# A change to a kernel

A Trainium2 kernel in Tile. Each change is traced through the code before it is run; then its result is given, and at the end why.

## The inputs

From the reference program:

~~~python
D_MODEL = 1024
BATCH = 1
SEQ = 128
DEPTH = 2
DEC_BATCH = 1
DEC_SEQ = 256
PAST_LEN = 128
GRID_W = 64
N_EVEN = (DEPTH + 1) // 2
N_ODD = DEPTH // 2
MLA_HEADS = 8
Q_LORA = 384
KV_LORA = 256
QK_NOPE = 64
QK_ROPE = 32
V_HEAD = 64
CONV_CH = 512
CONV_W = 31
CONV_PAD = CONV_W // 2
GQA_HEADS = 16
GQA_KV_HEADS = 4
GQA_HEAD_DIM = 64
D_FF = 2816
MACARON = 0.5
N_MOD = 9
Q_BLOCK = 128
ROPE_BASE = 10000.0
EPS = 1e-6
IN_A = Q_LORA + KV_LORA + QK_ROPE + 2 * CONV_CH
MIX_A = MLA_HEADS * V_HEAD + CONV_CH
IN_C = (GQA_HEADS + 2 * GQA_KV_HEADS) * GQA_HEAD_DIM
MIX_C = GQA_HEADS * GQA_HEAD_DIM
kernel_name = 'hybrid_mla_conformer_gqa_diffusion_step'
~~~

The reference program's inputs, by name, type and shape:

~~~text
x_prompt: float32 [1, 128, 1024]
x_sample: float32 [1, 256, 1024]
cache_mla_ckv: float32 [1, 1, 128, 256]
cache_mla_krope: float32 [1, 1, 128, 32]
cache_gqa_k: float32 [1, 1, 128, 4, 64]
cache_gqa_v: float32 [1, 1, 128, 4, 64]
c: float32 [1, 1024]
c_ctx: float32 [1024]
g_ff1: float32 [2, 1024]
w_ff1_in: float32 [2, 1024, 5632]
w_ff1_out: float32 [2, 2816, 1024]
g_mix: float32 [2, 1024]
g_ff2: float32 [2, 1024]
w_ff2_in: float32 [2, 1024, 5632]
w_ff2_out: float32 [2, 2816, 1024]
w_mod: float32 [2, 1024, 9216]
b_mod: float32 [2, 9216]
w_in_a: float32 [1, 1024, 1696]
g_q_lora: float32 [1, 384]
w_q_up: float32 [1, 384, 768]
g_kv_lora: float32 [1, 256]
w_kv_up: float32 [1, 256, 1024]
w_dw: float32 [1, 31, 512]
b_dw: float32 [1, 512]
g_conv_ln: float32 [1, 512]
b_conv_ln: float32 [1, 512]
w_out_a: float32 [1, 1024, 1024]
w_in_c: float32 [1, 1024, 1536]
g_q_head: float32 [1, 64]
g_k_head: float32 [1, 64]
w_out_c: float32 [1, 1024, 1024]
g_final: float32 [1024]
~~~

## The kernel

This version passes the check below. Parts that the changes do not touch are left out, as marked.

~~~python
from collections import deque
import concourse.bass as bass
import concourse.tile as tile
from concourse import mybir
F32 = mybir.dt.float32
F32R = mybir.dt.float32r
BF16 = mybir.dt.bfloat16
I32 = mybir.dt.int32
AF = mybir.ActivationFunctionType
ALU = mybir.AluOpType
AX = mybir.AxisListType
PSUM = bass.MemoryType.PSUM
P = 128
D = 1024
ND = D // P
DFF = 2816
NF = DFF // P
NH = NF // 2
T = 384
TL = 256
TC = T - TL
TB = T + 2
UN = 2048
HW = 448
EPS = 1e-6
SEG = ((0, TL, 0), (TL, T, 1))
NRAW, NRAWM = 3, 2
PB = (4, 2, 2)
LEAD = "m0 m1 u00 x0 m2 u10 m3 u20 x1 u01 m4 m5 m6 u11 x2 m7 x3 u21"
DVD = (5,)
WORK = ("e0 m0 c0 m1 k0 i00 g0 q1 l00 e1 k1 q0 g1 a0 e2 c1 h0 a1 m2 z1 h1 j0 e3 i10 j1 f00 k2 l10 c2 g2 m3 c3 a2 f10 "
        "i20 f01 h2 l20 f11 k3 i01 j2 g3 q3 f20 l01 q2 f02 a3 z2 h3 m4 z3 j3 f21 k4 m5 f12 g4 f22 m6 i11 f03 k6 q5 "
        "f13 a4 q4 a5 h4 l11 g6 f23 h5 j4 m7 q7 j5 q6 f04 a6 i21 z4 f14 h6 z5 l21 f05 k7 g7 j6 f24 z6 f15 a7 z7 h7 "
        "f25 j7 r f06 f16 f26 t f07 f17 f27")
F0 = 5
LATE = 400
ORD = (0, 1, 4, 5, 2, 6, 3)
BG1, BG2 = 9, 9
V_GF1, V_GMIX, V_GF2, V_GFIN, V_BMOD, V_C = 0, 16, 32, 48, 56, 200
V_GQL, V_GKVL, V_BDW, V_GLN, V_BLN, V_WDW, V_GQH, V_GKH = 216, 219, 221, 225, 229, 233, 357, 358
NV = 359
K_ID, K_ONE, K_HSEL, K_COL, K_GSUM = 0, 128, 256, 288, 289
NK = 291
SH1, SC1, G1, SHM, SCM, GM, SH2, SC2, G2 = range(9)
SWAP8 = [(i // 16) * 16 + (i % 16 + 8) % 16 for i in range(32)]
SWAP16 = [(i + 16) % 32 for i in range(32)]
def pair_col(i, k):
    return (k // 4 * 8 + i * 4 + k % 4) * P
class Step:
    def __init__(self, ap=None, cols=0, split=True, mm=None, post=None, ring="raw", add=False):
        self.ap, self.cols, self.split, self.mm, self.post, self.ring = ap, cols, split, mm, post, ring
        self.add = add
        self.raw = self.buf = None
        self.parts = []
    def w(self, c, n=P):
        for c0, c1, hi, lo in self.parts:
            if c0 <= c < c1:
                return hi[:, c - c0:c - c0 + n], lo[:, c - c0:c - c0 + n]
class Trunk:
    def __init__(self, nc, tc, a):
        self.nc, self.tc, self.a = nc, tc, a
        self.mods = {}
        self.sq = {}
        self.later = []
        self.mid = []
        self.bg = []
    def run(self):
        nc, tc, a = self.nc, self.tc, self.a
        with tc.tile_pool(name="const", bufs=1) as const, \
                tc.tile_pool(name="raw", bufs=NRAW) as rawp, \
                tc.tile_pool(name="split", bufs=4) as splitp, \
                tc.tile_pool(name="tmp", bufs=2) as tmp, \
                tc.tile_pool(name="pmm", bufs=PB[0], space=PSUM) as pmm, \
                tc.tile_pool(name="ptr", bufs=PB[1], space=PSUM) as ptr, \
                tc.tile_pool(name="pax", bufs=PB[2], space=PSUM) as pax:
            self.const, self.rawp, self.splitp, self.tmp = const, rawp, splitp, tmp
            self.pmm, self.ptr, self.pax = pmm, ptr, pax
            self.body()
    def ps_mm(self):
        return self.pmm.tile([P, 512], F32, tag="mm", name="ps_mm")
    def ps_tr(self):
        return self.ptr.tile([P, 512], F32, tag="tr", name="ps_tr")
    def ps_ax(self):
        return self.pax.tile([P, 512], F32, tag="ax", name="ps_ax")
    def tb(self, tag, cols=T, bufs=None, dt=F32):
        return self.tmp.tile([P, cols], dt, tag=tag, name=tag, bufs=bufs)
    def setup(self):
        nc, a, const = self.nc, self.a, self.const
        c = lambda shape, name, dt=F32: const.tile(shape, dt, tag=name, name=name)
# ... lines 90 to 103 left out
    def pad(self, cols):
        self.nc.gpsimd.memset(self.const.tile([P, cols], F32, tag=f"pad{cols}", name="pad"), 0.0)
    def take_h(self, dt):
        return [self.const.tile([P, ND, HW], dt, tag=n, name=n) for n in ("Hh", "Hl")]
    def load_e(self):
        self.eb = self.ffnp.tile([P, 2, D], F32, tag="eb", name="eb")
        self.nc.sync.dma_start(out=self.eb, in_=self.a["cc"].unsqueeze(0).to_broadcast([P, 2, D]))
        self.nc.scalar.activation(self.eb, self.eb, AF.Silu)
    def v(self, off, n=1):
        return self.vec[:, off:off + n]
    def split_half(self, s, h):
        self.split_hi(s, h)
        self.split_lo(s, h)
    def split_hi(self, s, h):
        half = UN // 2 if s.cols in (UN, UN // 2) else (s.cols // P + 1) // 2 * P
        c0, c1 = ((0, half), (half, s.cols))[h]
        if c0 == c1:
            return
        if s.buf:
            hi, lo = (b[:, c0:c1] for b in s.buf)
        else:
            hi, lo = (self.splitp.tile([P, UN // 2], F32R, tag=t, name="w" + t)[:, :c1 - c0] for t in ("hi", "lo"))
        self.nc.scalar.copy(hi, s.raw[:, c0:c1])
        s.parts.append((c0, c1, hi, lo))
    def split_lo(self, s, h):
        if h == len(s.parts):
            return
        c0, c1, hi, lo = s.parts[h]
        raw = s.raw[:, c0:c1]
        if s.add:
            self.nc.scalar.activation(lo, raw, AF.Copy, scale=-1.0)
            self.nc.gpsimd.dma_start(out=lo.bitcast(F32), in_=raw, accum_op=ALU.add)
        else:
            self.nc.vector.tensor_tensor(out=lo, in0=raw, in1=hi.bitcast(F32), op=ALU.subtract)
    def stream(self, steps):
        depth = {"raw": NRAW, "rawm": NRAWM}
        rest = {r: deque(s for s in steps if s.ap is not None and s.ring == r and s.raw is None)
                for r in depth}
        out = {r: deque() for r in depth}
        def load():
            def one(s):
                if len(out[s.ring]) == depth[s.ring]:
                    return False
                pool = self.rawp if s.ring == "raw" else self.ffnp
                s.raw = pool.tile([P, UN], F32, tag=s.ring, name=s.ring, bufs=depth[s.ring])
                self.nc.sync.dma_start(out=s.raw[:, :s.cols], in_=s.ap)
                out[s.ring].append(s)
                return True
            for r in ("raw", "rawm"):
                if r == "rawm" and i + 4 < mod1:
# ... lines 154 to 156 left out
        i = 0
        mod1 = min([k for k, s in enumerate(steps) if s.ring == "rawm"], default=0)
        load()
        done_split = {id(s) for s in steps if s.parts}
        def split(s):
            for h in range(2):
                self.split_half(s, h)
            done_split.add(id(s))
        consumed = set()
        def retire():
            for q in out.values():
                while q and id(q[0]) in consumed:
                    q.popleft()
            load()
        prev = None
        for i, s in enumerate(steps):
            want = 0
            for x in steps[i:]:
                if x.ap is not None and x.split:
                    if id(x) not in done_split:
                        if x.raw is None:
                            break
                        split(x)
                        consumed.add(id(x))
                        retire()
                    want += 1
                    if want == 2:
                        break
            if prev is not None and prev.post:
                prev.post()
            if s.mm:
                s.mm(s)
            while self.mid:
                self.mid.pop(0)()
            if s.ap is not None and not s.split:
                consumed.add(id(s))
            retire()
# ... lines 194 to 196 left out
            prev = s
        if prev is not None and prev.post:
            prev.post()
        while self.later:
            due, self.later = self.later, []
            for f in due:
                f()
    def pop_mid(self):
        if self.mid:
            self.mid.pop(0)()
    def pop_bg(self, n):
        for _ in range(n):
            self.bg = [q for q in self.bg if q]
            if not self.bg:
                return
            q = self.bg.pop(0)
            q.popleft()()
            self.bg.insert(1, q)
    def mm3(self, out, hi, lo, rh, rl, start, stop):
        mm = self.nc.tensor.matmul
        mm(out, lhsT=lo, rhs=rh, start=start, stop=False)
        mm(out, lhsT=hi, rhs=rl, start=False, stop=False)
        mm(out, lhsT=hi, rhs=rh, start=False, stop=stop)
    def start(self, units):
        nc, tc = self.nc, self.tc
        m = self.const.tile([P, ND, 2, 2], F32, tag="mstart", name="mstart")
        for s, t in zip(units, ("Gh2", "Gl2", "Gh1")):
            s.raw = self.ffnp.tile([P, UN], F32, tag=t, name="first")
        units[2].buf = [self.ffnp.tile([P, UN], F32R, tag=t, name="w" + t) for t in ("Gh3", "Gl3")]
        self.epad = self.ffnp.tile([P, ND, 32], F32, tag="Gl1", name="epad")
# ... lines 227 to 231 left out
        self.eb = self.ffnp.tile([P, 2, D], F32, tag="eb", name="eb")
        def mod_room(d):
            if d in (1, 3, 6):
                return self.ffnp.tile([P, UN], F32, tag="rawm", name="rawm", bufs=NRAWM)
            return self.rawp.tile([P, UN], F32, tag="raw", name="raw", bufs=NRAW)
        def load(o):
            kind, i = o[0], int(o[1])
            if kind == "m":
                raws[i] = mod_room(i)
                nc.sync.dma_start(out=raws[i], in_=self.a["wm0"][i])
            elif kind == "x":
                nc.sync.dma_start(out=self.X[:, 2 * i:2 * i + 2], in_=self.a["x"][:, 2 * i:2 * i + 2])
            else:
                c = int(o[2]) * UN // 2
                nc.sync.dma_start(out=units[i].raw[:, c:c + UN // 2], in_=units[i].ap[:, c:c + UN // 2])
        def quarter(q):
            c, h = q // 2, q % 2
            ps = bank["e", q] = self.ps_tr()
            for j in range(4):
                nc.tensor.matmul(ps[:, j * P:j * P + P], rhs=self.ident, start=True, stop=True,
                                 lhsT=self.epad[:, 4 * h + j, c:c + 1].to_broadcast([P, P]))
        def spread(q):
            c, h = q // 2, q % 2
            (nc.vector.tensor_copy if h else nc.scalar.copy)(self.eb[:, c, 512 * h:512 * h + 512], bank["e", q])
        def mod(d):
            if d in DVD:
                self.rows(raws[d].rearrange("p (v k) -> p v k", v=2), m[:, d])
                return
            ps = bank[d] = self.ps_ax()
            for kk in range(2):
                for j in range(4):
                    k = 2 * j + kk
                    nc.tensor.matmul(ps[32 * j:32 * j + 32, 0:256], lhsT=self.epad[:, k, :],
                                     rhs=raws[d][:, k * 256:k * 256 + 256], start=(kk == 0), stop=(kk == 1),
                                     tile_position=(0, 32 * j))
        def keep(d):
            bank["g", d] = self.tb("g")[:, 0:256]
            nc.scalar.copy(bank["g", d], bank[d][:, 0:256])
        def turn(d):
            ps, sb = bank[d], bank["g", d]
            for h in range(2):
                nc.tensor.matmul(ps[:, 256 + 2 * h:258 + 2 * h], lhsT=sb[:, P * h:P * h + P],
                                 rhs=self.cst[:, K_GSUM:K_GSUM + 2], start=True, stop=True)
        def bias(d):
            src = m[:, d] if d in DVD else bank[d][:, 256:260].rearrange("p (v c) -> p v c", v=2)
            b = self.vec[:, V_BMOD:V_BMOD + 2 * ND].rearrange("p (v d) -> p d v", v=2)[:, d].unsqueeze(2)
            nc.vector.tensor_tensor(out=m[:, d], in0=src, in1=b.to_broadcast([P, 2, 2]), op=ALU.add)
            nc.vector.tensor_scalar(out=m[:, d, SC1], in0=m[:, d, SC1], scalar1=1.0,
                                    scalar2=self.v(V_GF1 + d), op0=ALU.add, op1=ALU.mult)
# ... lines 281 to 291 left out
    def mod_ve_steps(self, l, v):
        nc = self.nc
        st = {}
        def unit(u):
            def go(s):
                if self.eb is None:
                    self.load_e()
                if u == 0:
                    st["m"] = self.const.tile([P, ND, 2], F32, tag=f"mod{l}_{v}", name=f"mod{l}_{v}")
                raw = s.raw.rearrange("p (d k) -> p d k", d=2)
                with self.tc.high_priority(offset=-LATE):
                    self.rows(raw, st["m"][:, 2 * u:2 * u + 2])
            return go
        def post():
            m = st["m"]
            o = V_BMOD + (l * 9 + v) * ND
            nc.vector.tensor_tensor(out=m, in0=m, in1=self.vec[:, o:o + ND].unsqueeze(2).to_broadcast([P, ND, 2]),
                                    op=ALU.add)
            self.mod_finish(l, v, m)
        return [Step(self.a["wmt"][l, v, u], UN, False, unit(u), post if u == 3 else None, "rawm") for u in range(4)]
    def rows(self, raw, out):
        for i in range(2):
            for c in range(2):
                junk = raw[:, i] if c else self.ffnp.tile([P, D], BF16, tag="junk", name="junk")
                self.nc.vector.scalar_tensor_tensor(out=junk, in0=raw[:, i], scalar=1.0, in1=self.eb[:, c],
                                                    op0=ALU.mult, op1=ALU.mult, accum_out=out[:, i, c:c + 1])
    def mod_finish(self, l, v, m):
        nc = self.nc
        if v in (SC1, SCM, SC2):
            g = {SC1: V_GF1, SCM: V_GMIX, SC2: V_GF2}[v] + l * ND
            nc.vector.scalar_tensor_tensor(
                out=m, in0=m, scalar=1.0,
                in1=self.vec[:, g:g + ND].unsqueeze(2).to_broadcast([P, ND, 2]),
                op0=ALU.add, op1=ALU.mult)
        elif v in (G1, G2):
            nc.vector.tensor_scalar(out=m, in0=m, scalar1=0.5, scalar2=None, op0=ALU.mult)
        self.mods[l, v] = m
    def make_h(self, d, sh, gm):
        self.make_hi(d, sh, gm)
        self.make_lo(d, sh, gm)
    def make_hi(self, d, sh, gm):
        nc = self.nc
        nc.scalar.copy(self.Hh[:, d, T:TB], sh)
        for s0, s1, c in SEG:
            nc.scalar.activation(self.Hh[:, d, s0:s1], self.X[:, d, s0:s1], AF.Copy, scale=gm[:, c:c + 1])
    def make_lo(self, d, sh, gm):
        nc = self.nc
        nc.vector.tensor_tensor(out=self.Hl[:, d, T:TB], in0=sh, in1=self.Hh[:, d, T:TB].bitcast(F32),
                                op=ALU.subtract)
        for s0, s1, c in SEG:
            nc.vector.scalar_tensor_tensor(
                out=self.Hl[:, d, s0:s1], in0=self.X[:, d, s0:s1], scalar=gm[:, c:c + 1],
                in1=self.Hh[:, d, s0:s1].bitcast(F32), op0=ALU.mult, op1=ALU.subtract)
    def square(self, d):
        self.square_of(d)
        self.square_add(d)
    def square_of(self, d):
        sq = self.sq[d] = self.ssq if d == 0 else self.tb("sa")
        self.nc.scalar.activation(sq, self.X[:, d, :], AF.Square)
    def square_add(self, d):
        if d:
            self.nc.vector.tensor_tensor(out=self.ssq, in0=self.ssq, in1=self.sq.pop(d), op=ALU.add)
    def sum_rsqrt(self):
        ps = self.ps_ax()
        self.token_sums(ps, self.ssq)
        self.r3 = self.tb("r3", 3)
        self.rsqrt(self.r3, ps[:, 0:3], 1.0 / D)
    def token_sums(self, ps, sq):
        for t in range(3):
            self.nc.tensor.matmul(ps[:, t:t + 1], lhsT=sq[:, t * P:t * P + P], rhs=self.one, start=True, stop=True)
    def sum_spread(self):
        self.spread(self.R, self.r3)
    def sum_r(self, wide):
        if not wide:
            self.sum_rsqrt()
            self.sum_spread()
            return
        ps = self.ps_ax()
        self.nc.tensor.matmul(ps[:, :T], lhsT=self.ones, rhs=self.ssq, start=True, stop=True)
        self.rsqrt(self.R, ps[:, :T], 1.0, self.tb("t2"), self.tb("g"))
    def spread(self, out, r):
        ps = self.ps_ax()
        self.turn_rows(ps, r)
        if out is not None:
            self.nc.scalar.copy(out, ps[:, :T])
        return ps
    def turn_rows(self, ps, r):
        g = r.shape[1] // 3
        n = P // g
        for t in range(3):
            for i in range(g):
                col = r[:, g * t + i:g * t + i + 1].to_broadcast([P, n])
                if g == 1:
                    self.nc.tensor.transpose(ps[:, t * P:t * P + P], col, self.ident)
                else:
                    self.nc.tensor.matmul(ps[n * i:n * i + n, t * P:t * P + P], lhsT=col, rhs=self.ident,
                                          start=True, stop=True, tile_position=(0, n * i))
    def rsqrt(self, out, src, scale, v=None, w=None):
        ve = self.nc.vector
        if v is None:
            v, w = (self.tb(t, 24)[:, :src.shape[1]] for t in ("rsv", "rsw"))
        ve.tensor_scalar(out=v, in0=src, scalar1=scale, scalar2=EPS, op0=ALU.mult, op1=ALU.add)
        ve.tensor_scalar(out=out.bitcast(I32), in0=v.bitcast(I32), scalar1=-0.5, scalar2=float(0x5F3759DF),
                         op0=ALU.mult, op1=ALU.add)
        for _ in range(3):
            ve.tensor_tensor(out=w, in0=out, in1=out, op=ALU.mult)
            ve.scalar_tensor_tensor(out=w, in0=w, scalar=-0.5, in1=v, op0=ALU.mult, op1=ALU.mult)
            ve.scalar_tensor_tensor(out=out, in0=w, scalar=1.5, in1=out, op0=ALU.add, op1=ALU.mult)
    def resid(self, d, ps, gate, nxt):
        nc = self.nc
        for s0, s1, c in SEG:
            nc.vector.scalar_tensor_tensor(
                out=self.X[:, d, s0:s1], in0=ps[:, s0:s1], scalar=gate[:, d, c:c + 1],
                in1=self.X[:, d, s0:s1], op0=ALU.mult, op1=ALU.add)
        if nxt is not None:
            l, sh, sc = nxt
            self.make_h(d, self.mods[l, sh][:, d], self.mods[l, sc][:, d])
        self.square(d)
        if nxt is None:
            if d == 0:
                self.Xg = self.take_h(F32)[0]
            nc.scalar.activation(self.Xg[:, d, :T], self.X[:, d], AF.Copy, scale=self.v(V_GFIN + d))
        elif d == ND - 1:
            self.mid.append(lambda: self.sum_r((l, sh) != (0, SHM)))
    def ffn(self, l, which, fill_in, fill_out, nxt, first=False):
# ... lines 417 to 419 left out
        steps = []
        with self.tc.tile_pool(name=f"ffn{l}{which}", bufs=1, reuse_waits="tile") as fp:
            self.ffnp = fp
            self.eb = None
            G = {}
            def gated(f):
                i = (f + 2) // 6
                if i not in G:
                    G[i] = [fp.tile([P, 6 if i else 4, T], F32R, tag=f"{t}{i}", name=t) for t in ("Gh", "Gl")]
                return [g[:, f - max(0, 6 * i - 2)] for g in G[i]]
            def in_step(f):
                st = {}
                def upto(s, n):
                    if "p" not in st:
                        st["p"] = (self.ps_tr(), self.ps_tr()) if s.buf else (self.ps_mm(), self.ps_mm())
                        st["k"] = 0
                    for k in range(st["k"], n):
                        for i, p in enumerate(st["p"]):
                            self.mm3(p[:, :TB], *s.w(pair_col(i, k)), self.Hh[:, k, :TB], self.Hl[:, k, :TB],
                                     k == 0, k == ND - 1)
                        if k == 4:
                            self.pop_mid()
                    st["k"] = n
                def post():
                    pa, pb = st["p"]
                    ba = self.tb("ba", 2)
                    nc.vector.tensor_copy(ba, pa[:, T:TB])
                    ta = self.tb("ta")
                    nc.vector.tensor_tensor(out=ta, in0=pa[:, :T], in1=self.R, op=ALU.mult)
                    sa = self.tb("sa")
                    for s0, s1, c in SEG:
                        nc.scalar.activation(sa[:, s0:s1], ta[:, s0:s1], AF.Silu, bias=ba[:, c:c + 1])
                    bb = self.tb("bb", 2)
                    nc.vector.tensor_copy(bb, pb[:, T:TB])
                    t2 = self.tb("t2")
                    nc.vector.tensor_tensor(out=t2, in0=pb[:, :T], in1=self.R, op=ALU.mult)
                    g = self.tb("g")
                    for s0, s1, c in SEG:
                        nc.vector.scalar_tensor_tensor(
                            out=g[:, s0:s1], in0=t2[:, s0:s1], scalar=bb[:, c:c + 1], in1=sa[:, s0:s1],
                            op0=ALU.add, op1=ALU.mult)
                    self.split_to(*gated(f), g)
# ... lines 462 to 464 left out
            def out_step(d, h, st):
                def mm(s):
                    if h == 0:
                        st["p"] = self.ps_mm()
                    for k in range(NH):
                        f = h * NH + k
                        self.mm3(st["p"][:, :T], *s.w(k * P), *gated(f), f == 0, f == NF - 1)
                def post():
                    self.resid(d, st["p"], self.mods[gkey], nxt)
                return Step(wo[d, h], NH * P, True, mm, post if h else None)
# ... lines 475 to 497 left out
            self.stream(steps)
    def in_unit(self, ap, posts, get=None, before=None, after=None, add=False):
        st = {}
        def mm(s):
            if before:
                before()
            ps = [(get or self.ps_mm)() for _ in posts]
            st["p"] = ps
            for k in range(ND):
                for i, p in enumerate(ps):
                    self.mm3(p[:, :TB], *s.w(pair_col(i, k)), self.Hh[:, k, :TB], self.Hl[:, k, :TB],
                             k == 0, k == ND - 1)
                if k == 4:
                    self.pop_mid()
            if after:
                after()
        def post():
            for f, p in zip(posts, st["p"]):
                f(p)
        return Step(ap, UN, True, mm, post, add=add)
    def norm_in(self, ps, out):
        nc = self.nc
        b = self.tb("ba", 2)
        nc.vector.tensor_copy(b, ps[:, T:TB])
        t = self.tb("ta")
        nc.vector.tensor_tensor(out=t, in0=ps[:, :T], in1=self.R, op=ALU.mult)
        for s0, s1, c in SEG:
            nc.scalar.activation(out[:, s0:s1], t[:, s0:s1], AF.Identity, bias=b[:, c:c + 1])
    def split_to(self, hi, lo, src):
        self.nc.scalar.copy(hi, src)
        self.nc.vector.tensor_tensor(out=lo, in0=src, in1=hi.bitcast(F32), op=ALU.subtract)
    def rope(self, x, cos, sin, swap, out, tmp):
        nc = self.nc
        t = tmp.tile([P, TL], F32, tag="rp", name="rp", bufs=2)
        nc.vector.stream_shuffle(out=t, in_=x, mask=swap)
        nc.vector.tensor_tensor(out=t, in0=t, in1=sin, op=ALU.mult)
        nc.vector.tensor_tensor(out=out, in0=x, in1=cos, op=ALU.mult)
        nc.vector.tensor_tensor(out=out, in0=out, in1=t, op=ALU.add)
    def attention(self, heads, pairs, pool=None):
        nc = self.nc
        S = {}
        room = []
        copy = nc.vector.tensor_copy if pool else nc.scalar.copy
        def scratch(i, h):
            if pool:
                return pool.tile([P, 7 * P], F32, tag=("pr", "pt")[i], name="pr", bufs=(4, 2)[i])
            if not room:
                room.extend(t.rearrange("p a b -> p (a b)") for t in self.take_h(F32))
            n = 4 + h % 2 if i else h % 4
            return room[n // 3][:, n % 3 * 7 * P:(n % 3 + 1) * 7 * P]
        def scores(hs, part=None):
            if part is None:
                scores(hs, 0)
# ... lines 551 to 597 left out
        def values(hs, MXh, MXl, ps=None):
            q = (ps or self.ps_tr)()
            self.turn_rows(q, Rm.pop(hs[0]))
            R = self.tb("g")
# ... lines 602 to 614 left out
        groups = [list(range(i, i + 2)) for i in range(0, len(heads), 2)]
        def first():
            scores(groups[0])
            softmax(groups[0])
        def ahead(i):
            if i + 1 < len(groups):
                scores(groups[i + 1])
        def group(i, MXh, MXl, ps=None):
            turn(groups[i], ps)
            values(groups[i], MXh, MXl, ps)
            if i + 1 < len(groups):
                softmax(groups[i + 1])
            self.pop_bg(BG2)
        def rest(MXh, MXl, i0=0):
            for i in range(i0, len(groups)):
                ahead(i)
                group(i, MXh, MXl)
        def laid(MXh, MXl, i0, unit):
            with self.tc.manual_schedule(engines={mybir.EngineType.Activation, mybir.EngineType.PE}):
                for i in range(i0, len(groups)):
# ... lines 635 to 637 left out
                    turn(groups[i])
                    for hs in nxt:
                        scores(hs, 1)
                    if nxt:
                        softmax(groups[i + 1])
                    else:
                        self.split_half(unit, 0)
                        self.split_half(unit, 1)
                    values(groups[i], MXh, MXl)
        return first, rest, ahead, group, laid
    def out_steps(self, w, MXh, MXl, gate, nxt):
        steps = []
        def step(u):
            st = {}
            def mm(s):
                get = self.ps_tr if u == 2 else self.ps_mm
                st["p"] = [get(), get()]
                for k in range(ND):
                    for i, p in enumerate(st["p"]):
                        self.mm3(p[:, :T], *s.w(pair_col(i, k)), MXh[:, k], MXl[:, k], k == 0, k == ND - 1)
            def post():
                for i, p in enumerate(st["p"]):
                    self.resid(2 * u + i, p, gate(), nxt)
            return Step(w[u], UN, True, mm, post)
        return [step(u) for u in range(ND // 2)]
    def out_halves(self, w, MXh, MXl, gate, nxt):
        half = UN // 2
        sts = [{} for _ in range(3)]
        def step(u, h):
            st = sts[u]
            def mm(s):
                if h == 0:
                    get = self.ps_tr if u == 2 else self.ps_mm
                    st["p"] = [get(), get()]
                for k in range(4 * h, 4 * h + 4):
                    for i, p in enumerate(st["p"]):
                        self.mm3(p[:, :T], *s.w(pair_col(i, k) - h * half), MXh[:, k], MXl[:, k],
                                 k == 0, k == ND - 1)
            def post():
                for i, p in enumerate(st["p"]):
                    self.resid(2 * u + i, p, gate(), nxt)
            return Step(w[u][:, h * half:h * half + half], half, True, mm, post if h else None, add=True)
        last = self.out_steps(w, MXh, MXl, gate, nxt)[3]
        last.add = True
        return [step(u, 0) for u in range(3)], [step(u, 1) for u in range(3)], last
    def mixer_a(self, l, nxt):
        nc, a, tc = self.nc, self.a, self.tc
        with tc.tile_pool(name="ma", bufs=1, reuse_waits="tile") as mp:
            t1 = lambda shape, name, dt=F32: mp.tile(shape, dt, tag=name, name=name)
            qT = [t1([P, T], f"qT{h}") for h in range(8)]
            kT = [t1([P, 512], f"kT{h}") for h in range(8)]
            Vt = t1([P, 4, 512], "Vt")
            ub = [t1([P, 429], f"ub{j}") for j in range(4)]
            acc = [t1([P, 399], f"acc{j}") for j in range(4)]
            rs, nrs = t1([P, 3], "rs"), t1([P, 3], "nrs")
            with tc.tile_pool(name="map", bufs=1, reuse_waits="tile") as pp:
                t2 = lambda shape, name, dt=F32: pp.tile(shape, dt, tag=name, name=name)
                cqh, cql = t2([P, 3, T], "cqh", F32R), t2([P, 3, T], "cql", F32R)
                cat = t2([P, 2, 512], "cat")
                cath, catl = t2([P, 2, 512], "cath", F32R), t2([P, 2, 512], "catl", F32R)
                krf = t2([P, 512], "krf")
                rope = t2([P, 2, TL], "ropea")
                ropeq = t2([P, 2, T], "ropeaq")
                nc.scalar.dma_start(out=rope, in_=a["ropea"])
                nc.scalar.dma_start(out=ropeq, in_=a["ropeaq"])
                nc.scalar.dma_start(out=cat[:, :, 0:P], in_=a["cckv"])
                nc.scalar.dma_start(out=krf[:, 0:P], in_=a["ckr"])
                for j in range(4):
                    nc.gpsimd.memset(ub[j], 0.0)
                sqs = []
                def square(sums, src):
                    sq = pp.tile([P, T], F32, tag="sqq", name="sqq", bufs=4)
                    nc.scalar.activation(sq, src, AF.Square)
                    if sums:
                        nc.vector.tensor_tensor(out=sums[0], in0=sums[0], in1=sq, op=ALU.add)
                    else:
                        sums.append(sq)
                def p_cq(i):
                    def f(ps):
                        q = self.tb("t2")
                        self.norm_in(ps, q)
                        square(sqs, q)
                        g = self.v(V_GQL + i)
                        nc.scalar.activation(cqh[:, i], q, AF.Copy, scale=g)
                        nc.vector.scalar_tensor_tensor(out=cql[:, i], in0=q, scalar=g, in1=cqh[:, i].bitcast(F32),
                                                       op0=ALU.mult, op1=ALU.subtract)
                        if i == 2:
                            def sums():
                                p = self.ps_ax()
                                self.token_sums(p, sqs[0])
                                self.rsqrt(rs, p[:, 0:3], 1.0 / 384)
                                sc = float(96) ** -0.5
                                nc.vector.tensor_scalar(out=nrs, in0=rs, scalar1=-sc, scalar2=None, op0=ALU.mult)
                                nc.vector.tensor_scalar(out=rs, in0=rs, scalar1=sc, scalar2=None, op0=ALU.mult)
                            self.later.append(sums)
                    return f
                kvs = []
                def p_ckv(i):
                    def f(ps):
                        self.norm_in(ps, cat[:, i, P:512])
                        square(kvs, cat[:, i, P:512])
                        if i == 1:
                            self.later.append(ckv_norm)
                    return f
                def ckv_norm():
                    p = self.ps_ax()
                    self.token_sums(p, kvs[0])
                    rk = self.tb("sa")
                    r = self.tb("r3", 3)
                    self.rsqrt(r, p[:, 0:3], 1.0 / 256)
                    self.spread(rk, r)
                    for i in range(2):
                        nc.vector.scalar_tensor_tensor(out=cat[:, i, P:512], in0=cat[:, i, P:512],
                                                       scalar=self.v(V_GKVL + i), in1=rk, op0=ALU.mult, op1=ALU.mult)
                        nc.scalar.dma_start(out=a["o_ckv"][i], in_=cat[:, i, T:512])
                    self.split_to(cath, catl, cat)
                def p_kr(ps):
                    self.norm_in(ps, krf[:, P:512])
                    nc.scalar.dma_start(out=a["o_kr"], in_=krf[32:64, T:512])
                    self.rope(krf[:, P:T], rope[:, 0], rope[:, 1], SWAP8, krf[:, P:T], pp)
                    for h in range(8):
                        r = slice(64, P) if h % 2 == 0 else slice(0, 64)
                        nc.scalar.copy(kT[h][r, :], krf[r, :])
                def p_ua(j):
                    def f(ps):
                        b = self.tb("ba", 2)
                        nc.vector.tensor_copy(b, ps[:, T:TB])
                        t = self.tb("ta")
                        nc.vector.tensor_tensor(out=t, in0=ps[:, :T], in1=self.R, op=ALU.mult)
                        ua[j] = (t, b)
                    return f
                ua = {}
                def p_ub(j):
                    def f(ps):
                        b = self.tb("bb", 2)
                        nc.vector.tensor_copy(b, ps[:, T:TB])
                        t = self.tb("t2")
                        nc.vector.tensor_tensor(out=t, in0=ps[:, :T], in1=self.R, op=ALU.mult)
                        g = self.tb("sa")
                        for s0, s1, c in SEG:
                            nc.scalar.activation(g[:, s0:s1], t[:, s0:s1], AF.Sigmoid, bias=b[:, c:c + 1])
                        at, ab = ua[j]
                        for (s0, s1, c), o in zip(SEG, (15, 286)):
                            nc.vector.scalar_tensor_tensor(out=ub[j][:, o:o + s1 - s0], in0=at[:, s0:s1],
                                                           scalar=ab[:, c:c + 1], in1=g[:, s0:s1],
                                                           op0=ALU.add, op1=ALU.mult)
                        taps(j)
                    return f
                def taps(j):
                    w = lambda t: self.v(V_WDW + j * 31 + t)
                    src = lambda t: ub[j][:, t:t + 399]
                    def tap(t):
                        if t == 0:
                            nc.vector.tensor_scalar(out=acc[j], in0=src(t), scalar1=w(t), scalar2=self.v(V_BDW + j),
                                                    op0=ALU.mult, op1=ALU.add)
                        else:
                            nc.vector.scalar_tensor_tensor(out=acc[j], in0=src(t), scalar=w(t), in1=acc[j],
                                                           op0=ALU.mult, op1=ALU.add)
                    self.bg.append(deque(lambda t=t: tap(t) for t in range(31)))
                def q_step(u):
                    def mm(s):
                        for h in range(4):
                            p = (self.ps_tr if u else self.ps_mm)()
                            for k in range(3):
                                self.mm3(p[:, :T], *s.w((3 * h + k) * P), cqh[:, k], cql[:, k], k == 0, k == 2)
                            nc.vector.tensor_tensor(out=qT[4 * u + h], in0=p[:, :T], in1=ropeq[:, h % 2], op=ALU.mult)
                    return Step(a["wqu"][u], 1536, True, mm, add=True)
                def kv_step():
                    st = {}
                    def mm(s):
                        for pr in range(4):
                            p = self.ps_mm()
                            for k in range(2):
                                self.mm3(p, *s.w(k * 1024 + pr * P), cath[:, k], catl[:, k], k == 0, k == 1)
                            nc.scalar.copy(kT[2 * pr][0:64, :], p[0:64, :])
                            nc.scalar.copy(kT[2 * pr + 1][64:P, :], p[64:P, :])
                        first()
                        for kt in range(4):
                            p = self.ps_tr()
                            c = slice(kt * P, kt * P + P)
                            for k in range(2):
                                self.mm3(p, cath[:, k, c], catl[:, k, c], *s.w(k * 1024 + 512, 512),
                                         k == 0, k == 1)
                            nc.scalar.copy(Vt[:, kt], p)
                    return Step(a["wkvu"], UN, True, mm, add=True)
                heads = []
                for h in range(8):
                    V = lambda kt, h=h: Vt[:, kt, 64 * h:64 * h + 64]
                    heads.append((qT[h], kT[h], slice(0, P), V, rs, nrs, h // 2, h % 2))
                first, rest, _, _, _ = self.attention(heads, False)
                w = a["wia"]
                def bg(s):
                    post = s.post
                    def f():
                        if post:
                            post()
                        self.pop_bg(BG1)
                    s.post = f
                    return s
                steps = [self.in_unit(w[j], [p_ua(j), p_ub(j)], add=True) for j in range(4)]
                steps += [self.in_unit(w[4], [p_ckv(0), p_ckv(1)], add=True),
                          self.in_unit(w[5], [p_kr, p_cq(0)], add=True),
                          self.in_unit(w[6], [p_cq(1), p_cq(2)], add=True)]
                steps = [steps[i] for i in ORD]
                steps += [q_step(0), kv_step(), q_step(1)]
                self.stream([bg(s) for s in steps])
            with tc.tile_pool(name="maa", bufs=1, reuse_waits="tile") as ap:
                MXh = ap.tile([P, 8, T], F32R, tag="MXh", name="MXh")
                MXl = ap.tile([P, 8, T], F32R, tag="MXl", name="MXl")
                rest(MXh, MXl)
                self.Hh, self.Hl = self.take_h(F32R)
                self.pop_bg(1000)
                ln = [Step(mm=lambda s, f=f: f()) for f in self.conv_ln(ub, acc, MXh, MXl)]
                first, second, last = self.out_halves(a["woa"], MXh, MXl, lambda: self.mods[l, GM], nxt)
                self.stream([x for p in zip(first, ln) for x in p] + second + [last])
    def conv_ln(self, ub, acc, MXh, MXl):
        nc = self.nc
        cols = ((0, TL), (271, 399))
        sq, st = [], {}
        def centre():
            p = self.ps_ax()
            for o, (c0, c1) in ((0, cols[0]), (TL, cols[1])):
                for j in range(4):
                    nc.tensor.matmul(p[:, o:o + c1 - c0], lhsT=self.ones, rhs=acc[j][:, c0:c1],
                                     start=(j == 0), stop=(j == 3))
            for j in range(4):
                for o, (c0, c1) in ((0, cols[0]), (TL, cols[1])):
                    nc.vector.scalar_tensor_tensor(out=acc[j][:, c0:c1], in0=p[:, o:o + c1 - c0], scalar=-2.0,
                                                   in1=acc[j][:, c0:c1], op0=ALU.mult, op1=ALU.add)
                s = ub[j][:, 0:399]
                nc.scalar.activation(s, acc[j], AF.Square)
                sq.append(s)
                if j % 2:
                    nc.vector.tensor_tensor(out=sq[j - 1], in0=sq[j - 1], in1=s, op=ALU.add)
        def scale():
            p = self.ps_ax()
            for t, c in enumerate((0, P, 271)):
                for j in (0, 2):
                    nc.tensor.matmul(p[:, t:t + 1], lhsT=sq[j][:, c:c + P], rhs=self.one, start=(j == 0), stop=(j == 2))
            r3 = st["r"] = self.tb("r3", 3)
            self.rsqrt(r3, p[:, 0:3], 1.0 / 512)
            nc.scalar.activation(self.tb("ba", 2), r3[:, 0:2], AF.Silu)
        def finish():
            r = self.spread(None, st["r"])
            for j in range(4):
                n = self.tb("ta")
                for o, (c0, c1) in ((0, cols[0]), (TL, cols[1])):
                    nc.vector.tensor_tensor(out=n[:, o:o + c1 - c0], in0=acc[j][:, c0:c1], in1=r[:, o:o + c1 - c0],
                                            op=ALU.mult)
                g = self.tb("g")
                nc.scalar.activation(g, n, AF.Silu, scale=self.v(V_GLN + j), bias=self.v(V_BLN + j))
                self.split_to(MXh[:, 4 + j], MXl[:, 4 + j], g)
        return centre, scale, finish
    def mixer_c(self, l, nxt):
        nc, a, tc = self.nc, self.a, self.tc
        with tc.tile_pool(name="mc", bufs=1, reuse_waits="tile") as mp:
            t1 = lambda shape, name, dt=F32: mp.tile(shape, dt, tag=name, name=name)
            MXh, MXl = t1([P, 8, T], "MXh", F32R), t1([P, 8, T], "MXl", F32R)
            qT = [t1([P, T], f"qT{h}") for h in range(8)]
            kT = [t1([P, 512], f"kT{h}") for h in range(2)]
            Vt = t1([P, 4, 256], "Vt")
            sc = [t1([P, 24], f"sc{i}") for i in range(2)]
# ... lines 900 to 905 left out
            for i in range(2):
                nc.scalar.dma_start(out=kT[i][:, 0:P], in_=a["cgk"][i])
            nc.scalar.dma_start(out=Vt[:, 0, :], in_=a["cgv"])
            nc.vector.stream_shuffle(out=gsw, in_=gq, mask=SWAP16)
# ... lines 910 to 912 left out
            def head_sums(sqs):
                p = self.ps_ax()
                for i, sq in enumerate(sqs):
                    for t in range(3):
                        nc.tensor.matmul(p[:, 6 * i + 2 * t:6 * i + 2 * t + 2], lhsT=sq[:, t * P:t * P + P],
                                         rhs=self.hsel, start=True, stop=True)
                r = mp.tile([P, 12], F32, tag="r12", name="r12", bufs=2)
                self.rsqrt(r, p[:, 0:12], 1.0 / 64)
                return r
            def head_sums4(sqs):
# ... lines 923 to 931 left out
                r = mp.tile([P, 24], F32, tag="r24", name="r24", bufs=1)
# ... lines 933 to 936 left out
            def p_k(i):
                def f(ps):
                    kb = mp.tile([P, T], F32, tag="kb", name="kb", bufs=2)
                    self.norm_in(ps, kb)
                    sq = mp.tile([P, T], F32, tag="sqk", name="sqk", bufs=2)
                    nc.scalar.activation(sq, kb, AF.Square)
                    kq.append((kb, sq))
                    if i == 1:
                        self.later.append(norm)
                return f
            def norm():
                r = head_sums([sq for _, sq in kq])
                for i, (kb, _) in enumerate(kq):
                    rk = mp.tile([P, T], F32, tag="rk", name="rk", bufs=1)
                    self.spread(rk, r[:, 6 * i:6 * i + 6])
                    nc.vector.scalar_tensor_tensor(out=kT[i][:, P:512], in0=kb, scalar=self.v(V_GKH), in1=rk,
                                                   op0=ALU.mult, op1=ALU.mult)
                    nc.scalar.dma_start(out=a["o_gk"][i], in_=kT[i][:, T:512])
                    self.rope(kT[i][:, P:T], rope[:, 0], rope[:, 1], SWAP16, kT[i][:, P:T], mp)
            def p_v(i):
                def f(ps):
                    vb = mp.tile([P, T], F32, tag="vb", name="vb", bufs=2)
                    self.norm_in(ps, vb)
                    nc.scalar.dma_start(out=a["o_gv"][i], in_=vb[:, TL:T])
                    def tr():
                        p = self.ps_tr()
                        for t in range(3):
                            nc.tensor.transpose(p[:, t * P:t * P + P], vb[:, t * P:t * P + P], self.ident)
                        nc.vector.tensor_copy(Vt[:, 1:4, i * P:i * P + P],
                                              p[:, 0:T].rearrange("p (a b) -> p a b", b=P))
                    self.later.append(tr)
                return f
            qq = []
            def p_q(i):
                def f(ps):
                    qb = mp.tile([P, T], F32, tag="qb", name="qb", bufs=2)
                    self.norm_in(ps, qb)
                    sq = mp.tile([P, T], F32, tag="sqq", name="sqq", bufs=4)
                    nc.scalar.activation(sq, qb, AF.Square)
                    self.rope(qb[:, :TL], ropeq[:, 0], ropeq[:, 1], SWAP16, qT[i][:, :TL], mp)
                    nc.scalar.activation(qT[i][:, TL:T], qb[:, TL:T], AF.Copy, scale=gq)
                    qq.append(sq)
                    if i % 4 == 3:
                        four = qq[-4:]
                        def sums():
                            r = head_sums4(four)
                            nc.vector.tensor_scalar(out=sc[i // 4], in0=r, scalar1=0.125, scalar2=None, op0=ALU.mult)
                            nc.vector.tensor_scalar(out=nsc[i // 4], in0=r, scalar1=-0.125, scalar2=None, op0=ALU.mult)
                        (self.mid if i == 3 else self.later).append(sums)
# ... lines 986 to 988 left out
            for i in range(8):
                for h in range(2):
                    kv = 2 * (i % 2) + h
                    V = lambda kt, kv=kv: Vt[:, kt, 64 * kv:64 * kv + 64]
# ... lines 993 to 1003 left out
            outs[0].raw = self.rawp.tile([P, UN], F32, tag="raw", name="raw", bufs=NRAW)
# ... lines 1005 to 1007 left out
    def body(self):
        nc, a = self.nc, self.a
        self.setup()
        W = lambda l, *vs: [s for v in vs for s in self.mod_ve_steps(l, v)]
        self.ffn(0, 0, W(0, G1, SCM, SHM), W(0, GM, SC2, SH2), (0, SHM, SCM), True)
        self.mixer_a(0, (0, SH2, SC2))
        self.ffn(0, 1, W(0, G2) + W(1, SC1, SH1), W(1, G1, SCM, SHM), (1, SH1, SC1))
        self.ffn(1, 0, W(1, GM), W(1, SC2, SH2), (1, SHM, SCM))
        self.mixer_c(1, (1, SH2, SC2))
        self.ffn(1, 1, W(1, G2), [], None)
        self.sum_rsqrt()
        self.store()
    def store(self):
# ... lines 1021 to 1028 left out
        for h in range(2):
            for t in range(3):
                y = self.splitp.tile([P, UN // 2], F32R, tag=("hi", "lo")[(h + t) % 2], name="y")[:, :512].bitcast(F32)
# ... lines 1032 to 1036 left out
_OUTS = {"y": (3, P, D), "o_ckv": (2, P, TC), "o_kr": (32, TC), "o_gk": (2, P, TC), "o_gv": (2, P, TC)}
def _rope_tables(np, dim, n=TL, width=64):
    half = dim // 2
    q = half // 2
    inv = np.float32(10000.0) ** (-np.arange(0, half, 2, dtype=np.float32) / np.float32(half))
    pos = (np.repeat(np.arange(n // width), width), np.tile(np.arange(width), n // width))
    cos, sin = np.zeros((dim, n), np.float32), np.zeros((dim, n), np.float32)
    for r in range(dim):
        ang = pos[r // half].astype(np.float32) * inv[r % q].astype(np.float32)
        cos[r] = np.cos(ang)
        sin[r] = np.sin(ang) * (-1 if r % half < q else 1)
    return cos, sin
# ... lines 1049 to 1099 left out
    tiles = lambda w: f(w.reshape(-1, P, w.shape[1] // P, P).transpose(2, 1, 0, 3))
# ... lines 1101 to 1117 left out
    out["woa"] = pair(tiles(i["w_out_a"][0]))
# ... lines 1119 to 1128 left out
def kernel(**inputs):
# ... lines 1130 to 1134 left out
    aps = {k: nc.dram_tensor(k, v.shape, F32, kind="ExternalInput").ap() for k, v in arrays.items()}
    for k, s in _OUTS.items():
        aps[k] = nc.dram_tensor(k, s, F32, kind="ExternalOutput").ap()
# ... lines 1138 to 1147 left out
~~~

## The check

Each version is built for the chip and then run in the instruction-level simulator with its race detector on. The run must end, and the outputs must be finite and agree with the reference within bounds. A version can fail by a data race, a semaphore race, a deadlock, NaN or inf, wrong values, a read of memory that it has not written, or a refusal by the build. The simulator fills memory that was never written with NaN and refuses most reads of bytes that still belong to an earlier tile. Tile gives a tile its slot at its first write; tiles of one tag take their slots in the order in which the code first writes them, while other ready work may be reordered; a deadlock over slots is found when the kernel is built.

## Change 1, to the kernel above

~~~diff
--- before.py
+++ after.py
@@ -135,7 +135,7 @@
             self.nc.gpsimd.dma_start(out=lo.bitcast(F32), in_=raw, accum_op=ALU.add)
         else:
             self.nc.vector.tensor_tensor(out=lo, in0=raw, in1=hi.bitcast(F32), op=ALU.subtract)
-    def stream(self, steps):
+    def stream(self, steps, ahead=2):
         depth = {"raw": NRAW, "rawm": NRAWM}
         rest = {r: deque(s for s in steps if s.ap is not None and s.ring == r and s.raw is None)
                 for r in depth}
@@ -180,7 +180,7 @@
                         consumed.add(id(x))
                         retire()
                     want += 1
-                    if want == 2:
+                    if want == ahead:
                         break
             if prev is not None and prev.post:
                 prev.post()
@@ -660,26 +660,28 @@
                     self.resid(2 * u + i, p, gate(), nxt)
             return Step(w[u], UN, True, mm, post)
         return [step(u) for u in range(ND // 2)]
-    def out_halves(self, w, MXh, MXl, gate, nxt):
+    def out_halves(self, w, MXh, MXl, gate, nxt, amid):
         half = UN // 2
-        sts = [{} for _ in range(3)]
+        sts = [{"p": {}} for _ in range(4)]
+        def part(u, h, tiles):
+            st = sts[u]
+            for k in range(4 * h, 4 * h + 4):
+                for i in tiles:
+                    if i not in st["p"]:
+                        st["p"][i] = ((self.ps_ax, self.ps_mm)[i] if u == 3 else self.ps_tr if u == 2 else self.ps_mm)()
+                    hi, lo = st[h].w(pair_col(i, k) - h * half)
+                    self.mm3(st["p"][i][:, :T], hi, lo, MXh[:, k], MXl[:, k], k == 0, k == ND - 1)
+                    amid.get((u, h, 2 * (k % 4) + i), lambda: None)()
         def step(u, h):
-            st = sts[u]
             def mm(s):
-                if h == 0:
-                    get = self.ps_tr if u == 2 else self.ps_mm
-                    st["p"] = [get(), get()]
-                for k in range(4 * h, 4 * h + 4):
-                    for i, p in enumerate(st["p"]):
-                        self.mm3(p[:, :T], *s.w(pair_col(i, k) - h * half), MXh[:, k], MXl[:, k],
-                                 k == 0, k == ND - 1)
+                part(u, h, (0,) if (u, h) == (3, 0) else (0, 1))
             def post():
-                for i, p in enumerate(st["p"]):
-                    self.resid(2 * u + i, p, gate(), nxt)
-            return Step(w[u][:, h * half:h * half + half], half, True, mm, post if h else None, add=True)
-        last = self.out_steps(w, MXh, MXl, gate, nxt)[3]
-        last.add = True
-        return [step(u, 0) for u in range(3)], [step(u, 1) for u in range(3)], last
+                for i in range(2):
+                    self.resid(2 * u + i, sts[u]["p"][i], gate(), nxt)
+            s = sts[u][h] = Step(w[u][:, h * half:h * half + half], half, True, mm, post if h else None, add=True)
+            return s
+        first, second = ([step(u, h) for u in range(4)] for h in range(2))
+        return first, second[:2] + [Step(mm=lambda s: part(3, 0, (1,)))] + second[2:]
     def mixer_a(self, l, nxt):
         nc, a, tc = self.nc, self.a, self.tc
         with tc.tile_pool(name="ma", bufs=1, reuse_waits="tile") as mp:
@@ -755,9 +757,10 @@
                     self.norm_in(ps, krf[:, P:512])
                     nc.scalar.dma_start(out=a["o_kr"], in_=krf[32:64, T:512])
                     self.rope(krf[:, P:T], rope[:, 0], rope[:, 1], SWAP8, krf[:, P:T], pp)
-                    for h in range(8):
-                        r = slice(64, P) if h % 2 == 0 else slice(0, 64)
-                        nc.scalar.copy(kT[h][r, :], krf[r, :])
+                    with tc.high_priority(offset=-LATE):
+                        for h in range(8):
+                            r = slice(64, P) if h % 2 == 0 else slice(0, 64)
+                            nc.scalar.copy(kT[h][r, :], krf[r, :])
                 def p_ua(j):
                     def f(ps):
                         b = self.tb("ba", 2)
@@ -847,9 +850,11 @@
                 rest(MXh, MXl)
                 self.Hh, self.Hl = self.take_h(F32R)
                 self.pop_bg(1000)
-                ln = [Step(mm=lambda s, f=f: f()) for f in self.conv_ln(ub, acc, MXh, MXl)]
-                first, second, last = self.out_halves(a["woa"], MXh, MXl, lambda: self.mods[l, GM], nxt)
-                self.stream([x for p in zip(first, ln) for x in p] + second + [last])
+                centre, scale, spread, finish = self.conv_ln(ub, acc, MXh, MXl)
+                first, second = self.out_halves(a["woa"], MXh, MXl, lambda: self.mods[l, GM], nxt,
+                                                {(1, 0, 1): centre, (2, 0, 3): scale, (3, 0, 0): spread})
+                with tc.manual_schedule(engines={mybir.EngineType.Activation, mybir.EngineType.PE}):
+                    self.stream(first + [Step(mm=lambda s: finish())] + second, 4)
     def conv_ln(self, ub, acc, MXh, MXl):
         nc = self.nc
         cols = ((0, TL), (271, 399))
@@ -869,16 +874,18 @@
                 sq.append(s)
                 if j % 2:
                     nc.vector.tensor_tensor(out=sq[j - 1], in0=sq[j - 1], in1=s, op=ALU.add)
+            nc.scalar.activation(self.tb("ba", 2), sq[3][:, 0:2], AF.Silu)
         def scale():
-            p = self.ps_ax()
+            p = st["p"] = self.ps_ax()
             for t, c in enumerate((0, P, 271)):
                 for j in (0, 2):
                     nc.tensor.matmul(p[:, t:t + 1], lhsT=sq[j][:, c:c + P], rhs=self.one, start=(j == 0), stop=(j == 2))
             r3 = st["r"] = self.tb("r3", 3)
             self.rsqrt(r3, p[:, 0:3], 1.0 / 512)
-            nc.scalar.activation(self.tb("ba", 2), r3[:, 0:2], AF.Silu)
+        def spread():
+            self.turn_rows(st["p"], st["r"])
         def finish():
-            r = self.spread(None, st["r"])
+            r = st["p"]
             for j in range(4):
                 n = self.tb("ta")
                 for o, (c0, c1) in ((0, cols[0]), (TL, cols[1])):
@@ -887,7 +894,7 @@
                 g = self.tb("g")
                 nc.scalar.activation(g, n, AF.Silu, scale=self.v(V_GLN + j), bias=self.v(V_BLN + j))
                 self.split_to(MXh[:, 4 + j], MXl[:, 4 + j], g)
-        return centre, scale, finish
+        return centre, scale, spread, finish
     def mixer_c(self, l, nxt):
         nc, a, tc = self.nc, self.a, self.tc
         with tc.tile_pool(name="mc", bufs=1, reuse_waits="tile") as mp:
~~~

### Trace

1. Diff, hunk by hunk.
 - `stream(self, steps, ahead=2)`: the split lookahead becomes a parameter. It touches the `hi`/`lo` tiles of `splitp` (tags `hi`, `lo`, 4 slots each) and the `raw` ring (3).
 - `out_halves`: four output pairs in half steps, each 1024 columns. `part` allocates PSUM on demand: u0, u1 from `mm`, u2 from `tr`, u3 tile 0 from `ax`, u3 tile 1 from `mm`. `amid` hooks run between matmul triples. An extra step `part(3, 0, (1,))` follows u1h1.
 - `p_kr`: the eight `kT` copies get priority offset `-LATE`.
 - `mixer_a`: the stream becomes u0h0, u1h0, u2h0, u3h0, finish, u0h1, u1h1, part(3,0,1), u2h1, u3h1, with `ahead` 4, under `manual_schedule` for Activation and PE.
 - `conv_ln`: the dummy Silu moves to `centre`; `scale` keeps its bank in `st["p"]`; the new `spread` turns `r3` into that bank; `finish` reads it.

2. Default lookahead. Every other caller omits `ahead`, so `want == ahead` is still `want == 2` there. Only the `woa` stream changes.

3. Indices of the halves. `pair_col(i, k) - h * half`, with half 1024: for h=0, i=0 gives 0..384 and i=1 gives 512..896. For h=1, k=4..7, `k // 4 * 8 * 128` is 1024, and subtracting 1024 gives the same ranges. `s.w` finds each of them in the single part (0, 1024). `split_hi` with cols 1024 gives halves (0,1024) and (1024,1024); the second returns, and `split_lo` returns at `h == len(s.parts)`. So each half step costs exactly one `hi` and one `lo` tile.

4. Hook keys. (1,0,1) is k=0, i=1 of u1h0: `centre`. (2,0,3) is k=1, i=1 of u2h0: `scale`. (3,0,0) is k=0, i=0 of u3h0: `spread`, and u3h0 runs `part(3, 0, (0,))`, so the key is reached. All three fire once, in the order centre, scale, spread, before `finish`.

5. Do the PSUM slots last? `mm`: u0 and u1 fill 4. u0's post is written at the start of the u1h1 step and u1's at the start of the part(3,0,1) step; the fifth `mm` tile is first written after both. `tr`: u2 takes 2. `ax`: centre takes one, scale the second, u3 tile 0 the third, which waits for the vector reads of `centre`. Those come from `acc`, written before, and do not depend on u3. The `ax` count closes.

6. Reuse of the `scale` bank. `rsqrt` reads `p[:, 0:3]` into `r3`; `turn_rows` with g = 1 transposes columns of `r3` into `ps[:, 0:384]`. The transposes need `r3`, hence the end of the `rsqrt` chain, which reads `p` only in its first instruction. A stale-statistic suspicion ends here: the data dependency through `r3` orders the overwrite. The three transposes accumulate nothing, so the per-bank clearing of has_written bits described in the Trainium skill's "PSUM — Partial Sum Buffer" page harms nothing, and the u3 group sits in another bank.

7. Dummy Silu in `centre`: it reads `sq[3][:, 0:2]`, part of `ub[3][:, 0:399]`, written by the Square just before. `ba` is a written scratch tile that nobody reads. It is legal on the scalar engine.

8. `kT` copies with lower priority: they read `krf` after `rope` and write half the partitions of each `kT`. `first()` reads `kT` later through tracked tiles, so values are unchanged. The scheduling inside `scores` is left out.

9. Split slots, with ahead 4. Number the `hi` tiles in order of first write. The loop over `steps[i:]` skips steps with `ap is None`.
 - i=0 (u0h0): splits u0h0, u1h0, u2h0, u3h0 as #1..#4. All four slots are used. Each split retires a raw slot and loads the next raw, so raws up to u2h1 are issued.
 - i=1 (u1h0): three are ready, then u0h1 is #5. It needs a slot; #1's readers, the u0h0 matmuls, precede it. It takes #1's slot. Raw of u3h1 is loaded.
 - i=2 (u2h0): u1h1 is #6, in #2's slot.
 - i=3 (u3h0): counting u3h0, u0h1, u1h1, then u2h1 as #7, in #3's slot.
 The first three reuses each rest on matmuls written before, which read only `MXh[:, 0..3]`.

10. i=4, the `finish` step: does the lookahead stop at three? `steps[4:]` has finish (skipped), u0h1, u1h1, (part step skipped), u2h1, u3h1. The count is 3 after u2h1, so u3h1 is split as #8, before `s.mm(s)` runs `finish`. `x.raw is None` does not break the loop, since its load was written at i=1.

11. Which slot can #8 take? #5, #6, #7 are not read yet: u0h1, u1h1, u2h1 lie ahead. Is #4 free? u3h0 ran only tile 0. Tile 1 is computed by `part(3, 0, (1,))`, whose `st[h].w(...)` is `sts[3][0].w`, columns 512..1023 of the same #4. That step is written after u1h1. So all four slots are occupied, and the first to come free is #5, after u0h1's matmuls.

12. What do u0h1's matmuls need? They read `MXh[:, k]`, `MXl[:, k]` for k = 4..7. `finish` writes them through `split_to(MXh[:, 4 + j], ...)`, whose first instruction is `self.nc.scalar.copy(hi, src)`, preceded by the scalar Silu of `g`. Both are on the Activation engine.

13. Where does #8 stand there? Its first write is `self.nc.scalar.copy(hi, s.raw[:, c0:c1])`, also Activation, written before those of `finish`. The whole stream is under `manual_schedule` with Activation and PE in the set, so the written order stands on both. The chain: copy of #8 waits for the u0h1 matmuls; they wait for the copy into `MXh[:, 4]`; that stands behind the copy of #8 on Activation. On PE, part(3,0,1), which would release #4, stands behind u0h1 too. This is a closed cycle. The `lo` tile #8 is in the same position.

14. Could another path free a slot? `hi` has `bufs=4`, `s.buf` is None for these steps, and no `mm` between i=0 and `finish` reads #4's second half. The former code, with lookahead 2 and last-unit splitting after the layer norm steps, held no such unread half. No line printed opens the cycle.

15. Weighing. PSUM counts, indices, hooks and the `r3` ordering hold. The slot cycle at the eighth `hi` tile depends on no timing, only on written order in Activation and PE, which `manual_schedule` appears by its arguments to fix. The forecast is a deadlock over `splitp` slots, found while the kernel is built. The remaining doubt is whether that context lets Activation pass a blocked copy.

Verdict before the run: it deadlocks (chance of passing: 5 in 100).

### Result

The version deadlocked.

~~~text
DeadlockException: Deadlock detected!
Tile whi_4511 (needed by I-4513, InstTensorCopy from kernel.py::126) is waiting for a slot of tag 'hi' of pool 'split' (bufs=4); all of that tag's slots are held by whi_4347, whi_4380, whi_4438, whi_4490.
Tile ta_4530 (needed by I-4531, InstTensorTensor from kernel.py::892) is waiting for a slot of tag 'ta' (without tag= or offset=, a tile's tag is its name) of pool 'tmp' (bufs=2); all of that tag's slots are held by ta_4516, ta_4523.
Tile raw_4749 (needed by I-4750, InstDMACopy from kernel.py::149) is waiting for a slot of tag 'raw' (without tag= or offset=, a tile's tag is its name) of pool 'raw' (bufs=3); all of that tag's slots are held by raw_4385, raw_4745, raw_4747.
If the tiles on a line above must be live at the same time, raise bufs= for their tag or give some of them another tag.
  line 1145, in kernel: with tile.TileContext(nc) as tc:
~~~

## Trying a fix

Steps 11 to 13 found this fault. Tile whi_4511 is their tile #8, needed by the copy at line 126 with all four `hi` slots held. ta_4530 at line 892 is `finish` stalled behind it. The argument `4` in `mixer_a` sets it off; u3h1 must be split after `finish`.

~~~diff
--- before.py
+++ after.py
@@ -855,5 +855,5 @@
                                                 {(1, 0, 1): centre, (2, 0, 3): scale, (3, 0, 0): spread})
                 with tc.manual_schedule(engines={mybir.EngineType.Activation, mybir.EngineType.PE}):
-                    self.stream(first + [Step(mm=lambda s: finish())] + second, 4)
+                    self.stream(first + [Step(mm=lambda s: finish())] + second, 3)
     def conv_ln(self, ub, acc, MXh, MXl):
         nc = self.nc
~~~

With `ahead` 3, the splits of u3h0, u0h1, u1h1 and u2h1 are written at i=1, 2, 3 and 4. The split of u3h1 comes at i=6, after `finish` and the u0h1 matmuls, so it takes #5's slot while #4 stays held for `part(3, 0, (1,))`. The raw ring and the PSUM counts still close. The remaining risk is a race or a second deadlock in the hooked schedule or the left-out lines, which the first fault hid. Chance of passing: 84 in 100.

The patched version passed the check.

The run confirms that a lookahead of 3 opens the cycle, and no second fault showed in the hooked schedule or the left-out lines; the patched version was not run on a chip. The patch cures the fault. It gives up one split of lookahead: u3h0 is split at index 1 rather than 0, and u3h1 at index 6. The other hunks passed only together, so no one of them is proven alone.

## Why change 1 failed

The rule comes from the check's statement on slots and from the written order. A tile gets its slot at its first write, and when all of the tag's slots are held that write waits until some holder has been used for the last time. Under `manual_schedule` for Activation and PE, a write on one of these two engines must not stand ahead, on its own engine, of an instruction that this last use needs.

Before the change a lookahead of 2 protected these lines. Of the second halves, only u0h1 and u1h1 had their splits written before the instructions of `finish`: u0h1, split at the `scale` step, took the fourth slot, and u1h1, split at the `finish` step, took that of u0h0, whose matmuls were written earlier. That stream also stood outside `manual_schedule`. No half step left part of its tile for later.

On a chip. The build stops while the instructions are being ordered, so no program exists and nothing reaches a chip.

The trace in hindsight. The forecast of a deadlock was right, and by the true cause. Steps 9 to 13 decided it and hold, step 10 with the eighth split before `finish` and step 11 with the half-read fourth tile. The result settles step 15's doubt: Activation did not pass the blocked copy. Step 2's claim about every other caller rests partly on left-out `mixer_c` lines, and step 8 leans on the left-out `scores`. The failing run does not show the PSUM count of step 5 or the `r3` ordering of step 6, but the patched version keeps those lines and passed.

To carry over. When a change widens split lookahead or defers reading part of a tile under a fixed engine order, list at each step which of the tag's slots are still unread. Then check that the next first write does not stand ahead of the instructions that the releasing matmuls need.
